# A change to a kernel

A Trainium2 kernel in raw Bass. Each change is traced through the code before it is run; then its result is given, and at the end why.

## The inputs

From the reference program:

~~~python
D_MODEL = 1024
BATCH = 1
SEQ = 1024
DEPTH = 1
D_MIX = D_MODEL
D_SSM = D_MIX // 2
SSM_GROUP = 16
N_SSM_GROUPS = D_SSM // SSM_GROUP
SSM_STATE = 64
N_DIR = 2
DT_MIN = 1e-3
DT_MAX = 1e-1
N_HEADS = 8
QK_NOPE_DIM = 64
QK_ROPE_DIM = 32
V_HEAD_DIM = 64
D_ATTN = N_HEADS * V_HEAD_DIM
Q_LORA_RANK = 256
KV_LORA_RANK = 128
ROPE_THETA = 10000.0
Q_BLOCK = 128
D_IN = D_SSM + Q_LORA_RANK + KV_LORA_RANK + QK_ROPE_DIM
N_EXPERTS = 64
TOP_K = 6
N_EXPERT_GROUPS = 8
TOPK_GROUPS = 4
D_EXPERT = 256
N_SHARED = 1
ROUTED_SCALE = 2.5
EXPERT_BLOCK = 128
DEEPNORM_ALPHA = (2 * DEPTH) ** 0.25
DEEPNORM_BETA = (8 * DEPTH) ** -0.25
LN_EPS = 1e-5
RMS_EPS = 1e-6
kernel_name = "hybrid_s5_mla_moe_deepnorm_encoder"
~~~

The reference program's inputs, by name, type and shape:

~~~text
x: float32 [1, 1024, 1024]
w_in: float32 [1, 1024, 928]
lam_re: float32 [1, 2, 32, 64]
lam_im: float32 [1, 2, 32, 64]
log_dt: float32 [1, 2, 32]
b_re: float32 [1, 2, 32, 64, 16]
b_im: float32 [1, 2, 32, 64, 16]
c_re: float32 [1, 2, 32, 16, 64]
c_im: float32 [1, 2, 32, 16, 64]
d_skip: float32 [1, 512]
w_glu: float32 [1, 512, 512]
b_glu: float32 [1, 512]
q_norm_g: float32 [1, 256]
w_uq: float32 [1, 256, 768]
kv_norm_g: float32 [1, 128]
w_ukv: float32 [1, 128, 1024]
w_o: float32 [1, 1024, 1024]
ln1_g: float32 [1, 1024]
ln1_b: float32 [1, 1024]
w_router: float32 [1, 1024, 64]
router_bias: float32 [1, 64]
we_gate: float32 [1, 64, 1024, 256]
we_up: float32 [1, 64, 1024, 256]
we_down: float32 [1, 64, 256, 1024]
ws_gate: float32 [1, 1024, 256]
ws_up: float32 [1, 1024, 256]
ws_down: float32 [1, 256, 1024]
ln2_g: float32 [1, 1024]
ln2_b: float32 [1, 1024]
~~~

## The kernel

This version passes the check below. Parts that the changes do not touch are left out, as marked.

~~~python
import math
from contextlib import ExitStack
import concourse.bass as bass
from concourse import mybir
f32 = mybir.dt.float32
i32 = mybir.dt.int32
u32 = mybir.dt.uint32
ALU = mybir.AluOpType
ACT = mybir.ActivationFunctionType
AX = mybir.AxisListType
P = 128
D = 1024
SEQ = 1024
T = 8
NC = SEQ // T
KD = D // P
D_SSM = 512
G = 32
CH = 16
# ... lines 20 to 27 left out
N_EXPERTS = 64
TOP_K = 6
EGROUPS = 8
TOP_GROUPS = 4
F = 256
KF = F // P
QD = 32
NQ = P // QD
DQUART = D // NQ
RING = 4
OVER = SEQ * TOP_K // P
# ... lines 39 to 41 left out
COLS = OVER + N_EXPERTS
ROUTED_SCALE = 2.5
ALPHA = 2.0 ** 0.25
LN_EPS = 1e-5
# ... lines 46 to 49 left out
def makers(nc, ctx, stage, held=None, side=None):
    def sb(name, shape, dt):
        return ctx.enter_context(nc.sbuf_tensor(f"{stage}_{name}", shape, dt, side=side))
    def ps(name, shape):
        return ctx.enter_context(nc.psum_tensor(f"{stage}_{name}", shape, f32))
    def sem(name):
        held.append(nc.alloc_semaphore(name=f"{stage}_{name}"))
        return held[-1]
    return sb, ps, sem
# ... lines 59 to 65 left out
        self.x_in = given["x"]
# ... lines 67 to 72 left out
        self.ws_up, self.ws_down, self.ln2_g, self.ln2_b = [given[n] for n in ("ws_up", "ws_down", "ln2_g", "ln2_b")]
        self.consts, self.out = [given[n] for n in ("consts", "out")]
class Chain:
    def __init__(self, eng, sem, base=0):
        self.eng, self.sem, self.base, self.n = eng, sem, base, 0
    def link(self, ins):
        self.n += 1
        ins.then_inc(self.sem, 1)
        self.eng.wait_ge(self.sem, self.base + self.n)
# ... lines 82 to 106 left out
def persistent(nc, ctx, k):
    sb, _, _ = makers(nc, ctx, "all")
# ... lines 109 to 123 left out
    k.part = const[:, C_PART:C_PART + 1]
# ... lines 125 to 132 left out
    k.sum_d = nc.dram_tensor("sum_d", (SEQ + P, D), f32).ap()
# ... lines 134 to 137 left out
def project(nc, k):
    DG = 2 * G
# ... lines 140 to 142 left out
    with ExitStack() as ctx:
        sb, ps, sem = makers(nc, ctx, "proj", k.held)
# ... lines 145 to 154 left out
        p_x = ps("p_x", [P, 2, KD, P])
# ... lines 156 to 158 left out
        x_in = [sem(f"x_in{t}") for t in range(T)]
        x_turned, xT_dve, xT_act = sem("x_turned"), sem("xT_dve"), sem("xT_act")
        c_done, c_read, sq_done, ms_done, rms_done = sem("c_done"), sem("c_read"), sem("sq_done"), sem("ms_done"), sem("rms_done")
        u_done, u_read, scaled, c_turned, cT_read, own = sem("u_done"), sem("u_read"), sem("scaled"), sem("c_turned"), sem("cT_read"), sem("own")
# ... lines 163 to 173 left out
        b1 = sb("b1", [P, DG, CH], f32)
        b2 = sb("b2", [P, DG, CH], f32)
# ... lines 176 to 184 left out
        block = ctx.enter_context(nc.Block())
        @block.sync
        def _(sp):
# ... lines 188 to 216 left out
        def _(pe):
            def turn_x(t):
# ... lines 219 to 222 left out
                for half in range(2):
                    for q in range(4):
                        kk = half * 4 + q
# ... lines 226 to 277 left out
        def _(act):
# ... lines 279 to 283 left out
            for t in range(T):
# ... lines 285 to 289 left out
                nc.scalar.activation(sq[:, 0:KV_RANK], c[:, t, Q_RANK:Q_RANK + KV_RANK], ACT.Square,
                                     accum_out=ssq[:, 1, t:t + 1]).then_inc(sq_done, 1)
# ... lines 292 to 303 left out
        def _(dve):
# ... lines 305 to 416 left out
def attention(nc, k):
    SCALE = DQ ** -0.5
    with ExitStack() as ctx:
        sb, ps, sem = makers(nc, ctx, "att", k.held)
# ... lines 421 to 427 left out
        bias = sb("bias", [P, 2], f32)
# ... lines 429 to 440 left out
        o_done, o_read, own = sem("o_done"), sem("o_read"), sem("own")
# ... lines 442 to 444 left out
        block = ctx.enter_context(nc.Block())
        @block.sync
        def _(sp):
            def load(h, u):
                sp.dma_start(wq[:, u], k.w_uq[0].rearrange("(k p) n -> p k n", p=P)[:, :, bass.ds(h * DQ, DQ)]).then_inc(w_in[u], 16)
                sp.dma_start(wkv[:, u, :], k.w_ukv[0][:, bass.ds(h * (NOPE + DV), NOPE + DV)]).then_inc(w_in[u], 16)
            load(0, 0)
            load(1, 1)
            with sp.Fori(1, HEADS // 2) as hh:
                for u in range(2):
                    h = hh * 2 + u
                    sp.wait_ge(part_done, (h - 1) * len(PARTS))
                    load(h, u)
        @block.tensor
        def _(pe):
# ... lines 460 to 466 left out
            def part(h, u, i, nth_weights=None, first=False):
# ... lines 468 to 525 left out
        def _(act):
# ... lines 527 to 538 left out
            def head(hh, u, following):
                h = hh * 2 + u
                for t in range(T):
                    n = h * T + t
                    act.wait_ge(biased, n + 1)
                    nc.scalar.activation(pr[:, t % 2, :], p_s[:, t % 2, :], ACT.Exp, bias=bias[:, t % 2:t % 2 + 1], scale=SCALE,
                                         accum_out=total[:, t % 4:t % 4 + 1]).then_inc(probs, 1)
# ... lines 546 to 557 left out
        def _(dve):
# ... lines 559 to 571 left out
            def finish(ch, h, t):
                dve.wait_ge(o_done, h * T + (t + 1))
                ch.link(nc.vector.reciprocal(rtotal[:, t % 2:t % 2 + 1], total[:, t % 4:t % 4 + 1]))
                nc.vector.tensor_scalar(k.o[:, t, bass.ds(h * DV, DV)], p_o[:, 0:DV], rtotal[:, t % 2:t % 2 + 1], None,
                                        ALU.mult).then_inc(o_read, 1)
# ... lines 577 to 600 left out
def s5_scan(nc, k):
    GB = 8
    NG = 2 * GB
    S = T + 1
    with ExitStack() as ctx:
        sb, ps, sem = makers(nc, ctx, "ssm", k.held)
# ... lines 607 to 630 left out
        p_y = ps("p_y", [P, 2, 4, NC])
# ... lines 632 to 635 left out
        v_done, g_done, y_done, y_kept, own, own_p = sem("v_done"), sem("g_done"), sem("y_done"), sem("y_kept"), sem("own"), sem("own_p")
        block = ctx.enter_context(nc.Block())
        NBATCH = G // GB
        @block.sync
        def _(sp):
            sp.sem_inc(y_out, 1)
            uv = k.u_d.rearrange("(g c) (j n) -> j c g n", c=CH, j=T)
            for j in range(T):
                sp.dma_start(U[j * CH:(j + 1) * CH, :, :], uv[j]).then_inc(u_in, 16)
            yv = k.ys_d.rearrange("(g c) (j n) -> j c g n", c=CH, j=T)
            with sp.Fori(0, NBATCH) as b:
                sp.wait_ge(ka_done, b + 1)
                for j in range(T):
                    sp.dma_start(kt[j * CH:(j + 1) * CH, :, :],
                                 ka[:, :, T - 1 - j:2 * T - 1 - j, :].rearrange("c g l d -> c g (l d)")).then_inc(kt_in, 16)
                sp.wait_ge(y_kept, b * 2 + 2)
                for j in range(T):
                    sp.dma_start(yv[j][:, bass.ds(b * GB, GB), :], ysb[j * CH:(j + 1) * CH, :, :]).then_inc(y_out, 16)
            sp.wait_ge(y_out, 16 * T * NBATCH + 1)
        @block.tensor
        def _(pe):
# ... lines 657 to 708 left out
        def _(act):
# ... lines 710 to 729 left out
        def _(dve):
# ... lines 731 to 762 left out
            with dve.Fori(0, NBATCH) as b:
                ch = Chain(dve, own, b * LINKS)
                def combine(out, pr, pi, x, y, op, n):
                    w = [P, GB, n, CH]
                    nc.vector.tensor_tensor(ta[:, :, 0:n, :], pr.unsqueeze(3).to_broadcast(w), x.unsqueeze(2).to_broadcast(w), ALU.mult)
                    ch.link(nc.vector.tensor_tensor(tb[:, :, 0:n, :], pi.unsqueeze(3).to_broadcast(w), y.unsqueeze(2).to_broadcast(w), ALU.mult))
                    return nc.vector.tensor_tensor(out, ta[:, :, 0:n, :], tb[:, :, 0:n, :], op)
# ... lines 770 to 779 left out
                def edges(d):
# ... lines 781 to 783 left out
                    combine(ed1[:, d * GB:(d + 1) * GB], pw[:, 0], pw[:, 1], k.e1[:, dg, :], k.c2[:, dg, :], ALU.subtract, S).then_inc(ed_done, 1)
# ... lines 785 to 787 left out
                for d in range(2):
                    dg = bass.ds(b * GB + d * G, GB)
                    pw = k.pb[:, :, dg, 1:S] if d == 0 else k.pw[:, :, dg, 0:T]
                    combine(vs[:, d * GB:(d + 1) * GB], pw[:, 0], pw[:, 1], k.b1[:, dg, :], k.b2[:, dg, :], ALU.add, T).then_inc(vs_done, 1)
# ... lines 792 to 802 left out
                dve.sem_inc(ka_done, 1)
# ... lines 804 to 806 left out
def s5_gate(nc, k):
    GELU = 2.0 * math.sqrt(2.0 / math.pi)
    with ExitStack() as ctx:
        sb, ps, sem = makers(nc, ctx, "glu", k.held)
# ... lines 811 to 819 left out
        cub, sig, s_done, z_done, z_sig, own = sem("cub"), sem("sig"), sem("s_done"), sem("z_done"), sem("z_sig"), sem("own")
        block = ctx.enter_context(nc.Block())
        @block.sync
        def _(sp):
            for m in range(4):
                rows = slice(m * P, (m + 1) * P)
                sp.dma_start(y[:, m, :], k.ys_d[rows, :]).then_inc(yu_in[m], 16)
                sp.dma_start(u[:, m, :], k.u_d[rows, :]).then_inc(yu_in[m], 16)
            sp.dma_start(w[:, :, :], k.w_glu[0].rearrange("(k p) n -> p k n", p=P)).then_inc(w_in, 16)
            sp.dma_start(k.mix_w[:, :, :], k.w_o[0].rearrange("(k p) n -> p k n", p=P)).then_inc(k.mix_w_in, 16)
            sp.dma_start(k.ws_gu[:, :, 0:F], k.ws_gate[0].rearrange("(p k) n -> p k n", k=KD)).then_inc(k.ws_in, 16)
            sp.dma_start(k.ws_gu[:, :, F:2 * F], k.ws_up[0].rearrange("(p k) n -> p k n", k=KD)).then_inc(k.ws_in, 16)
            sp.dma_start(k.ws_dn[:, :, :], k.ws_down[0].rearrange("(k p) n -> p k n", p=P)).then_inc(k.ws_in, 16)
        @block.scalar
        def _(act):
            for m in range(4):
                rows = slice(m * P, (m + 1) * P)
                act.dma_start(skip[:, m:m + 1], k.d_skip[0, rows].rearrange("(p o) -> p o", o=1)).then_inc(skip_in, 16)
            for m in range(4):
                rows = slice(m * P, (m + 1) * P)
                act.dma_start(bg[:, m:m + 1], k.b_glu[0, rows].rearrange("(p o) -> p o", o=1)).then_inc(bg_in, 16)
            for m in range(4):
                act.wait_ge(cub, m + 1)
                nc.scalar.activation(sg[:, m, :], k.sT[:, m, :], ACT.Sigmoid, scale=GELU).then_inc(sig, 1)
            act.wait_ge(bg_in, 64)
            for m in range(4):
                act.wait_ge(z_done, 2 * m + 2)
                act.wait_ge(s_done, 4)
                nc.scalar.activation(sg[:, m, :], p_z[:, m, :], ACT.Sigmoid, bias=bg[:, m:m + 1]).then_inc(z_sig, 1)
        @block.tensor
        def _(pe):
            pe.wait_ge(w_in, 16)
            for kk in range(4):
                pe.wait_ge(s_done, kk + 1)
                for m in range(4):
                    for half in range(2):
                        last = nc.tensor.matmul(p_z[:, m, half * 512:(half + 1) * 512], w[:, kk, m * P:(m + 1) * P],
                                                k.sT[:, kk, half * 512:(half + 1) * 512], start=(kk == 0), stop=(kk == 3))
                        if kk == 3:
                            last.then_inc(z_done, 1)
        @block.vector
        def _(dve):
# ... lines 862 to 876 left out
            dve.wait_ge(z_done, 8)
# ... lines 878 to 889 stand in the diff
    one = bass.ds(expert, 1)
    eng.dma_start(gate_up[:, 0, :], k.we_gate[0].rearrange("e (p k) f -> e p (k f)", k=KD)[one].rearrange("e p w -> (e p) w")).then_inc(k.gu_in[slot], 16)
    eng.dma_start(gate_up[:, 1, :], k.we_up[0].rearrange("e (p k) f -> e p (k f)", k=KD)[one].rearrange("e p w -> (e p) w")).then_inc(k.gu_in[slot], 16)
    eng.dma_start(down[:, :], k.we_down[0].rearrange("e (p k) n -> e p (k n)", k=KF)[one].rearrange("e p w -> (e p) w")).then_inc(k.dn_in[slot], 16)
def mix_norm_route(nc, k):
    with ExitStack() as ctx:
        sb, ps, sem = makers(nc, ctx, "mix", k.held)
# ... lines 897 to 899 left out
        g1 = sb("g1", [P, D], f32)
        b1 = sb("b1", [P, D], f32)
        oT = sb("oT", [P, 2, 4, P], f32)
        r = sb("r", [P, D], f32)
        stats = sb("stats", [P, 2, 6], f32)
        mv = sb("mv", [P, 2, 2], f32)
        std = sb("std", [P, 2], f32)
        rstd = sb("rstd", [P, 1], f32)
# ... lines 908 to 921 left out
        k.x1T = sb("x1T", [P, KD, SEQ], f32)
# ... lines 923 to 938 left out
        p_m = ps("p_m", [P, 2, D])
        p_x = ps("p_x", [P, KD, P])
        p_o = ps("p_o", [P, 512])
        p_log = ps("p_log", [P, 512])
        p_rank, p_log = p_o[:, 0:N_EXPERTS], p_log[:, 0:N_EXPERTS]
# ... lines 944 to 950 stand in the diff
        x_turned, xT_act, logits = sem("x_turned"), sem("xT_act"), sem("logits")
        score_done, member_done, ranked, rank_read, own = sem("score_done"), sem("member_done"), sem("ranked"), sem("rank_read"), sem("own")
        gu_done, sig_done, h_done = sem("gu_done"), sem("sig_done"), sem("h_done")
        block = ctx.enter_context(nc.Block())
        @block.sync
        def _(sp):
            sp.dma_start(g1[:, :], k.ln1_g.to_broadcast([P, D])).then_inc(ln_in, 16)
            sp.dma_start(b1[:, :], k.ln1_b.to_broadcast([P, D])).then_inc(ln_in, 16)
            sp.dma_start(w_r[:, :, :], k.w_router[0].rearrange("(p k) n -> p k n", k=KD)).then_inc(wr_in, 16)
            sp.dma_start(r_bias[:, :], k.router_bias.to_broadcast([P, N_EXPERTS])).then_inc(wr_in, 16)
# ... lines 961 to 964 left out
            for t in range(T):
                sp.wait_ge(x1_done, t + 1)
# ... lines 967 to 970 left out
            sp.dma_start(k.over_expert[0:1, :], k.expert_d[0:OVER].rearrange("(o p) -> o p", o=1)).then_inc(expert_in, 16)
            sp.wait_ge(scattered, 16 * T * TOP_K)
            sp.dma_start(entries[OVER:COLS, :, :].rearrange("b s o -> b (s o)"),
                         k.slot_d[0:N_EXPERTS * P, :].rearrange("(b s) o -> b (s o)", s=P)).then_inc(main_in, 16)
            for t in range(T):
                sp.wait_ge(x1_out[t], 16)
# ... lines 977 to 1000 stand in the diff
                                         k.slot_d.rearrange("(b s) o -> b (s o)", s=P),
                                         bass.IndirectOffsetOnAxis(ap=where_i[0:OVER, 1:2], axis=0)).then_inc(over_in, 16)
        @block.tensor
        def _(pe):
# ... lines 1005 to 1028 left out
            def turn_x(t):
                pe.wait_ge(x1_done, t + 1)
                for half in range(2):
                    for q in range(4):
                        kk = half * 4 + q
# ... lines 1034 to 1044 left out
            def rank(t):
                pe.wait_ge(member_done, t + 1)
# ... lines 1047 to 1051 left out
            turn_o(0)
            turn_o(1)
# ... lines 1054 to 1065 stand in the diff
                    turn_o(t + 3)
                if t + 2 < T:
# ... lines 1068 to 1083 stand in the diff
                nc.tensor.transpose(p_x[:, NQ + c, 0:COLS], entries[:, :, 1 + c], k.ident[0:COLS, 0:COLS])
            pe.wait_ge(spread_done, 1)
            for g in range(NQ):
                last = nc.tensor.transpose(p_x[:, g, 0:COLS], spread[:, g, :, :].rearrange("b q i -> b (q i)"), k.ident[0:COLS, 0:COLS])
            last.then_inc(table_turned, 1)
        @block.scalar
        def _(act):
            def keep_oT(t):
                act.wait_ge(o_turned, t + 1)
                nc.scalar.activation(oT[:, t % 2, :, :].rearrange("p k t -> p (k t)"), p_o[:, :], ACT.Copy).then_inc(oT_done, 1)
            def deviation(t):
                act.wait_ge(var_done, t + 1)
                nc.scalar.activation(std[:, t % 2:t % 2 + 1], mv[:, t % 2, 1:2], ACT.Sqrt).then_inc(std_done, 1)
            def gate(n):
                act.wait_ge(gu_done, n + 1)
                if n >= 2:
                    act.wait_ge(h_done, n - 1)
                nc.scalar.activation(sig[:, n % 2, :], p_m[:, n % 2, 0:512], ACT.Sigmoid).then_inc(sig_done, 1)
# ... lines 1102 to 1105 left out
            for t in range(T):
                act.wait_ge(x_turned, 2 * t + 2)
                nc.scalar.activation(k.x1T[:, :, t * P:(t + 1) * P], p_x[:, :, :], ACT.Copy).then_inc(xT_act, 1)
                if t + 3 < T:
                    keep_oT(t + 3)
                if t + 1 < T:
                    deviation(t + 1)
# ... lines 1113 to 1117 left out
            gate(3)
        @block.vector
# ... lines 1120 to 1125 stand in the diff
                    cols = slice(half * 512, (half + 1) * 512)
                    dve.wait_ge(mixed, 2 * t + half + 1)
                    nc.vector.scalar_tensor_tensor(r[:, cols], k.x[:, t, cols], ALPHA, p_m[:, t % 2, cols], ALU.mult, ALU.add).then_inc(mix_read, 1)
                dve.wait_ge(mix_read, 2 * t + 2)
                nc.vector.bn_stats(stats[:, 0, :], r[:, 0:512])
                ch.link(nc.vector.bn_stats(stats[:, 1, :], r[:, 512:D]))
# ... lines 1132 to 1143 stand in the diff
                ch.link(nc.vector.tensor_tensor(choice[:, :], sc, r_bias[:, :], ALU.add))
                for g in range(EGROUPS):
# ... lines 1146 to 1163 left out
                nc.vector.tensor_reduce(member[:, t % 2, :], hot[:, :, :].rearrange("p k e -> p e k"), AX.X, ALU.add).then_inc(member_done, 1)
# ... lines 1165 to 1170 left out
            def place(t):
                dve.wait_ge(ranked, t + 1)
                nc.vector.tensor_tensor(hots[:, :, :], hot[:, :, :], p_rank.unsqueeze(1).to_broadcast([P, TOP_K, N_EXPERTS]),
                                        ALU.mult).then_inc(rank_read, 1)
                dve.wait_ge(rank_read, t + 1)
                ch.link(nc.vector.tensor_reduce(rank[:, :], hots[:, :, :], AX.X, ALU.add))
                ch.link(nc.vector.tensor_scalar(level[:, :], rank[:, :], 1.0 / P, 0.5 / P - 0.5, ALU.mult, ALU.add))
                ch.link(nc.vector.tensor_scalar(level[:, :], level[:, :], ROUND, ROUND, ALU.add, ALU.subtract))
                ch.link(nc.vector.scalar_tensor_tensor(rank[:, :], level[:, :], float(P * (N_EXPERTS - 1)), rank[:, :], ALU.mult, ALU.add))
                ch.link(nc.vector.scalar_tensor_tensor(rank[:, :], k.picked[:, t, :], float(P), rank[:, :], ALU.mult, ALU.add))
                nc.vector.tensor_copy(k.dest[:, t * TOP_K:(t + 1) * TOP_K], rank[:, :]).then_inc(dest_done, 1)
            def hidden(n):
                out = k.s_hT[:, n % KF, n // KF * 512:(n // KF + 1) * 512]
                dve.wait_ge(sig_done, n + 1)
                ch.link(nc.vector.tensor_tensor(out, sig[:, n % 2, :], p_m[:, n % 2, 0:512], ALU.mult))
                nc.vector.tensor_tensor(out, out, p_m[:, n % 2, 512:D], ALU.mult).then_inc(h_done, 1)
            tokens = k.tok.unsqueeze(2).to_broadcast([P, T, TOP_K])
# ... lines 1188 to 1192 left out
            dve.wait_ge(blank_done, 1)
            norm(0)
# ... lines 1195 to 1200 stand in the diff
                if t == 0:
# ... lines 1202 to 1212 stand in the diff
                ch.link(nc.vector.scalar_tensor_tensor(over[:, :], p_rank, float(P * m), over[:, :], ALU.is_gt, ALU.add))
            ch.link(nc.vector.tensor_tensor_scan(over_end[:, :], k.ones[:, 0:N_EXPERTS], over[:, :], 0.0, ALU.mult, ALU.add))
            ch.link(nc.vector.tensor_scalar(le[:, :], over_end[:, :], k.part, None, ALU.is_le))
# ... lines 1216 to 1219 left out
            ch.link(nc.vector.scalar_tensor_tensor(where[:, 2:3], where[:, 2:3], -1.0, k.part, ALU.mult, ALU.add))
# ... lines 1221 to 1224 left out
            hidden(2)
            dve.wait_ge(main_in, 16)
            dve.wait_ge(over_in, 16)
# ... lines 1228 to 1236 stand in the diff
    E = N_EXPERTS
    with ExitStack() as ctx:
        sb, ps, sem = makers(nc, ctx, "moe", k.held)
        k.moe_gu = [sb(f"gu{e}", [P, 2, KD * F], f32) for e in range(RING)]
        k.moe_dn = [sb(f"dn{e}", [P, KF * D], f32) for e in range(RING)]
        k.gu_in = [sem(f"gu_in{e}") for e in range(RING)]
        k.dn_in = [sem(f"dn_in{e}") for e in range(RING)]
        xg = sb("xg", [P, 2, NQ, DQUART], f32)
        x1_quarters = k.x1_d.rearrange("n (q w) -> (n q) w", q=NQ)
        xgT = sb("xgT", [P, 2, KD, P], f32)
        sig = sb("sig", [P, 2, F], f32)
        gs = sb("gs", [P, 2, F], f32)
# ... lines 1249 to 1257 stand in the diff
        p_s = ps("p_s", [P, 2, 512])
        xg_in = [sem(f"xg_in{u}") for u in range(2)]
        y_out = sem("y_out")
        x_turned = sem("x_turned")
        gu_done = sem("gu_done")
# ... lines 1263 to 1268 left out
        y_dve = sem("y_dve")
        y_act = sem("y_act")
        idx_done = sem("idx_done")
# ... lines 1272 to 1283 stand in the diff
            with sp.Fori(1, E // RING) as ee:
                for v in range(RING):
                    e = ee * RING + v
                    sp.wait_ge(gu_done, e - (RING - 1))
                    sp.wait_ge(y_done, e * 2 - (2 * RING - 2))
                    load_expert(sp, k, v, e)
            def load_over(j, v):
                expert = sp.value_load(k.over_expert[0:1, bass.ds(j, 1)], min_val=0, max_val=E - 1)
                sp.wait_ge(gu_done, j + (E - (RING - 1)))
                sp.wait_ge(y_done, j * 2 + (2 * E - (2 * RING - 2)))
# ... lines 1294 to 1299 left out
            with sp.Fori(1, OVER // RING) as round_, sp.If(n_over > round_ * RING):
                for v in range(RING):
                    with sp.If(n_over > round_ * RING + v):
                        load_over(round_ * RING + v, v)
# ... lines 1304 to 1322 stand in the diff
                pool.wait_ge(y_dve, n + 1)
# ... lines 1324 to 1346 stand in the diff
            with pool.If(n_over > 0):
                scatter(E, 0, 0)
            for j in range(1, 4):
                with pool.If(n_over > j):
                    gather(E + j, j, j % 2, j, free=E + j - 1)
                    scatter(E + j, j % 2, j)
            with pool.Fori(1, OVER // 4) as round_, pool.If(n_over > round_ * 4):
                for v in range(4):
                    j = round_ * 4 + v
                    with pool.If(n_over > j):
                        gather(j + E, j, v % 2, v, free=j + (E - 1))
                        scatter(j + E, v % 2, v)
            pool.wait_ge(y_out, n_over * 16 + 16 * E)
            pool.sem_inc(all_out, 1)
        @block.tensor
        def _(pe):
            def gate_up(n, c):
# ... lines 1364 to 1366 left out
                for kk in range(KD):
                    last = nc.tensor.matmul(p_gu[:, u, :], xgT[:, u, kk, :], k.moe_gu[v][:, :, kk * F:(kk + 1) * F],
                                            start=(kk == 0), stop=(kk == KD - 1))
                last.then_inc(gu_done, 1)
# ... lines 1371 to 1376 left out
            def down(n, c, first=False):
# ... lines 1378 to 1380 left out
                if not first:
                    pe.wait_ge(y_dve, e)
                    pe.wait_ge(y_act, e)
# ... lines 1384 to 1414 left out
            with pe.Fori(0, OVER // RING) as round_, pe.If(n_over > round_ * RING):
                for v in range(RING):
                    with pe.If(n_over > round_ * RING + v):
                        gate_up(round_, v + E)
                        turn_h(round_, v + E)
                        down(round_, v + E)
        @block.scalar
        def _(act):
# ... lines 1423 to 1453 stand in the diff
            def turn_x(e, u, gathered, free):
                dve.wait_ge(xg_in[u], gathered)
                if free is not None:
                    dve.wait_ge(gu_done, free)
                nc.vector.transpose(xgT[:, u].rearrange("p k (g i) -> p g k i", g=NQ),
                                    xg[:, u].rearrange("p g (j k) -> p g k j", k=KD)).then_inc(x_turned, 1)
            def hidden(e, u):
                dve.wait_ge(sig_done, e + 1)
                nc.vector.tensor_tensor(gs[:, u, :], sig[:, u, :], p_gu[:, u, 0:F], ALU.mult).then_inc(gs_done, 1)
                dve.wait_ge(gs_done, e + 1)
                nc.vector.tensor_tensor(h[:, u, :], gs[:, u, :], p_gu[:, u, F:2 * F], ALU.mult).then_inc(h_done, 1)
# ... lines 1465 to 1475 stand in the diff
                nc.vector.scalar_tensor_tensor(k.x[:, t, cols], k.x[:, t, cols], ALPHA, p_s[:, n % 2, :], ALU.mult, ALU.add).then_inc(s_read, 1)
                if n == 2 * T - 4:
                    turn_x(0, 0, LANDED, None)
            turn_x(1, 1, LANDED, None)
            hidden(0, 0)
# ... lines 1481 to 1503 stand in the diff
                    j = round_ * 4 + v
                    with dve.If(n_over > j):
# ... lines 1506 to 1583 stand in the diff
        persistent(nc, ctx, k)
        shared = ctx.enter_context(ExitStack())
        with ExitStack() as mixers:
            with ExitStack() as states:
                sb, _, _ = makers(nc, states, "states", side="right")
                k.b1, k.b2, k.c1, k.c2, k.e1, k.f2 = [sb(n, [P, 2 * G, CH], f32) for n in ("b1", "b2", "c1", "c2", "e1", "f2")]
# ... lines 1590 to 1593 left out
                with ExitStack() as latents:
                    sb, _, _ = makers(nc, latents, "latents", side="right")
# ... lines 1596 to 1599 left out
                    mixer_tile, _, _ = makers(nc, mixers, "mixers")
                    k.o = mixer_tile("o", [P, T, 512], f32)
                    attention(nc, k)
# ... lines 1603 to 1610 stand in the diff
            k.ws_in = sem("ws_in")
            with ExitStack() as mix_weights:
                sb, _, sem = makers(nc, mix_weights, "mix", k.late, side="right")
                k.mix_w = sb("w_o", [P, KD, D], f32)
                k.ws_gu = sb("gu", [P, KD, 2 * F], f32)
                k.mix_w_in = sem("w_o_in")
                s5_gate(nc, k)
                hand_back(nc, k.held)
# ... lines 1619 to 1625 stand in the diff
def kernel(**inputs):
# ... lines 1627 to 1642 left out
~~~

## The check

Each version is built for the chip and then run in the instruction-level simulator with its race detector on. The run must end, and the outputs must be finite and agree with the reference within bounds. A version can fail by a data race, a semaphore race, a deadlock, NaN or inf, wrong values, a read of memory that it has not written, or a refusal by the build. The simulator fills memory that was never written with NaN and refuses most reads of bytes that still belong to an earlier tile.

## Change 1, to the kernel above

~~~diff
--- before.py
+++ after.py
@@ -878,12 +878,11 @@
             for m in range(4):
                 dve.wait_ge(z_sig, m + 1)
                 ch.link(nc.vector.tensor_tensor(k.sT[:, m, :], k.sT[:, m, :], sg[:, m, :], ALU.mult))
-def shared_gate_up(nc, k, n, sums):
+def shared_gate_up(nc, k, n, part, sums):
     half, f = n // KF, n % KF
-    for part in range(2):
-        for kk in range(KD):
-            last = nc.tensor.matmul(sums[:, part * 512:(part + 1) * 512], k.ws_gu[:, kk, part * F + f * P:part * F + (f + 1) * P],
-                                    k.x1T[:, kk, half * 512:(half + 1) * 512], start=(kk == 0), stop=(kk == KD - 1))
+    for kk in range(KD):
+        last = nc.tensor.matmul(sums[:, part * 512:(part + 1) * 512], k.ws_gu[:, kk, part * F + f * P:part * F + (f + 1) * P],
+                                k.x1T[:, kk, half * 512:(half + 1) * 512], start=(kk == 0), stop=(kk == KD - 1))
     return last
 def load_expert(eng, k, slot, expert):
     gate_up, down = k.moe_gu[slot], k.moe_dn[slot]
@@ -944,7 +943,7 @@
         wr_in, ln_in = sem("wr_in"), sem("ln_in")
         blank_done, blank_d, dest_done, scattered = sem("blank_done"), sem("blank_d"), sem("dest_done"), sem("scattered")
         where_done, expert_d, expert_in, over_in = sem("where_done"), sem("expert_d"), sem("expert_in"), sem("over_in")
-        main_in, spread_done, table_turned, scaled = sem("main_in"), sem("spread_done"), sem("table_turned"), sem("scaled")
+        main_in, spread_done, table_turned = sem("main_in"), sem("spread_done"), sem("table_turned")
         x1_out = [sem(f"x1_out{t}") for t in range(T)]
         o_turned, oT_done, mixed, mix_read = sem("o_turned"), sem("oT_done"), sem("mixed"), sem("mix_read")
         var_done, std_done, x1_done = sem("var_done"), sem("std_done"), sem("x1_done")
@@ -977,24 +976,15 @@
             sp.wait_ge(expert_in, 16)
         @block.gpsimd
         def _(pool):
-            def shift(t):
-                pool.wait_ge(scaled, t + 1)
-                nc.gpsimd.tensor_tensor(k.x[:, t, :], r[:, :], b1[:, :], ALU.add).then_inc(x1_done, 1)
             def scatter(t):
                 pool.wait_ge(dest_done, t + 1)
                 for q in range(TOP_K):
                     n = t * TOP_K + q
                     nc.gpsimd.indirect_dma_start(k.slot_d[:, :], bass.IndirectOffsetOnAxis(ap=k.dest[:, n:n + 1], axis=0),
                                                  k.entry[:, t, q, :], None).then_inc(scattered, 16)
-            pool.wait_ge(ln_in, 32)
             pool.wait_ge(blank_d, 16 * (BLOCKS // P))
-            shift(0)
-            for t in range(T):
-                if t + 1 < T:
-                    shift(t + 1)
-                if t:
-                    scatter(t - 1)
-            scatter(T - 1)
+            for t in range(T):
+                scatter(t)
             pool.wait_ge(where_done, 1)
             pool.wait_ge(scattered, 16 * T * TOP_K)
             nc.gpsimd.indirect_dma_start(entries[0:OVER, :, :].rearrange("b s o -> b (s o)"), None,
@@ -1054,12 +1044,14 @@
             mix(0)
             turn_o(2)
             mix(1)
-            def shared(n):
+            def shared(n, part):
                 if n == 0:
                     pe.wait_ge(k.ws_in, 48)
                 if n >= 2:
                     pe.wait_ge(h_done, n - 1)
-                shared_gate_up(nc, k, n, p_m[:, n % 2, :]).then_inc(gu_done, 1)
+                last = shared_gate_up(nc, k, n, part, p_m[:, n % 2, :])
+                if part:
+                    last.then_inc(gu_done, 1)
             for t in range(T):
                 turn_x(t)
                 if t + 3 < T:
@@ -1068,16 +1060,19 @@
                     mix(t + 2)
                 else:
                     pe.wait_ge(mix_read, 2 * t + 2)
-                    shared(t + 2 - T)
+                    shared(t + 2 - T, 0)
                 if t:
                     rank(t - 1)
                 route(t)
-            shared(2)
+                if t + 2 >= T:
+                    shared(t + 2 - T, 1)
             pe.wait_ge(rank_read, T - 1)
             rank(T - 1)
             pe.wait_ge(rank_read, T)
             nc.tensor.matmul(p_rank, k.ones, seen[:, T % 2, :], start=True, stop=True).then_inc(ranked, 1)
-            shared(3)
+            for n in range(2, 4):
+                for part in range(2):
+                    shared(n, part)
             pe.wait_ge(main_in, 16)
             pe.wait_ge(over_in, 16)
             for c in range(2):
@@ -1120,6 +1115,7 @@
         def _(dve):
             ch = Chain(dve, own)
             def norm(t):
+                xt = k.x[:, t, :]
                 if t:
                     dve.wait_ge(x1_done, t)
                 for half in range(2):
@@ -1132,12 +1128,12 @@
                 ch.link(nc.vector.bn_aggr(mv[:, t % 2, :], stats[:, :, :].rearrange("p a b -> p (a b)")))
                 ch.link(nc.vector.tensor_scalar(mv[:, t % 2, 1:2], mv[:, t % 2, 1:2], LN_EPS, None, ALU.add))
                 nc.vector.tensor_copy(rstd[:, :], mv[:, t % 2, 1:2]).then_inc(var_done, 1)
+                if t == 0:
+                    dve.wait_ge(ln_in, 32)
+                ch.link(nc.vector.scalar_tensor_tensor(r[:, :], r[:, :], mv[:, t % 2, 0:1], g1[:, :], ALU.subtract, ALU.mult))
                 dve.wait_ge(std_done, t + 1)
                 ch.link(nc.vector.reciprocal(rstd[:, :], std[:, t % 2:t % 2 + 1]))
-                ch.link(nc.vector.tensor_scalar(r[:, :], r[:, :], mv[:, t % 2, 0:1], rstd[:, 0:1], ALU.subtract, ALU.mult))
-                if t == 0:
-                    dve.wait_ge(ln_in, 32)
-                nc.vector.tensor_tensor(r[:, :], r[:, :], g1[:, :], ALU.mult).then_inc(scaled, 1)
+                nc.vector.scalar_tensor_tensor(xt, r[:, :], rstd[:, 0:1], b1[:, :], ALU.mult, ALU.add).then_inc(x1_done, 1)
             def route(t):
                 sc = score[:, t % 2, :]
                 dve.wait_ge(score_done, t + 1)
@@ -1195,6 +1191,8 @@
             for t in range(T):
                 if t + 1 < T:
                     norm(t + 1)
+                if t == T - 1:
+                    hidden(0)
                 if t:
                     place(t - 1)
                 route(t)
@@ -1202,11 +1200,8 @@
                     ch.link(nc.vector.tensor_copy(seen[:, 1, :], member[:, 0, :]))
                 else:
                     ch.link(nc.vector.tensor_tensor(seen[:, (t + 1) % 2, :], seen[:, t % 2, :], member[:, t % 2, :], ALU.add))
-                if t == T - 1:
-                    dve.sem_inc(member_done, 1)
-                    hidden(0)
+            place(T - 1)
             hidden(1)
-            place(T - 1)
             dve.wait_ge(ranked, T + 1)
             ch.link(nc.vector.tensor_scalar(over[:, :], p_rank, float(P), None, ALU.is_gt))
             for m in range(2, LEVELS):
@@ -1228,9 +1223,9 @@
             nc.vector.tensor_copy(spread[:, :, :, :], entries[:, :, 0].rearrange("b (g i) -> b g i", g=NQ)
                                   .unsqueeze(2).to_broadcast([COLS, NQ, NQ, QD])).then_inc(spread_done, 1)
             dve.wait_ge(table_turned, 1)
-            ch.link(nc.vector.tensor_scalar(k.block_tok[:, :, :].rearrange("p b g -> p g b"), p_x[:, 0:NQ, 0:COLS],
+            ch.link(nc.vector.tensor_scalar(k.block_idx[:, :, 0:NQ].rearrange("p b g -> p g b"), p_x[:, 0:NQ, 0:COLS],
                                             float(NQ), k.quad, ALU.mult, ALU.add))
-            ch.link(nc.vector.tensor_copy(k.block_dst[:, :], p_x[:, NQ, 0:COLS]))
+            ch.link(nc.vector.tensor_copy(k.block_idx[:, :, NQ], p_x[:, NQ, 0:COLS]))
             ch.link(nc.vector.tensor_copy(k.block_w[:, :], p_x[:, NQ + 1, 0:COLS]))
             hidden(3)
 def moe_experts(nc, k):
@@ -1249,9 +1244,15 @@
         h = sb("h", [P, 2, F], f32)
         hT = sb("hT", [P, 2, KF, P], f32)
         y = sb("y", [P, 2, D], f32)
-        idx = sb("idx", [P, 2, NQ], i32)
-        dst = sb("dst", [P, 4, 1], i32)
-        wgt = sb("wgt", [P, 4, 1], f32)
+        idx = sb("idx", [P, 4, NQ + 1], i32)
+        g2 = sb("g2", [P, D], f32)
+        b2 = sb("b2", [P, D], f32)
+        junk = sb("junk", [P, D], f32)
+        tot = sb("tot", [P, 2, T], f32)
+        nmean = sb("nmean", [P, T], f32)
+        var = sb("var", [P, T], f32)
+        std = sb("std", [P, T], f32)
+        rstd = sb("rstd", [P, T], f32)
         p_gu = ps("p_gu", [P, 2, 2 * F])
         p_h = ps("p_h", [P, 512])
         p_y = ps("p_y", [P, D])
@@ -1272,12 +1273,17 @@
         wiped = sem("wiped")
         idx_seen, y_taken, all_out = sem("idx_seen"), sem("y_taken"), sem("all_out")
         s_done, s_read = sem("s_done"), sem("s_read")
-        sum_out = sem("sum_out")
+        sum_out, ln_in, own = sem("sum_out"), sem("ln2_in"), sem("ln2_own")
+        sum_in = [sem(f"sum_in{t}") for t in range(T)]
+        added, mean_done, squared, var_done = sem("added"), sem("mean_done"), sem("squared"), sem("var_done")
+        std_done, out_done, out_sent = sem("std_done"), sem("out_done"), sem("out_sent")
         block = ctx.enter_context(nc.Block())
         @block.sync
         def _(sp):
             for e in range(RING):
                 load_expert(sp, k, e, e)
+            sp.dma_start(g2[:, :], k.ln2_g.to_broadcast([P, D])).then_inc(ln_in, 16)
+            sp.dma_start(b2[:, :], k.ln2_b.to_broadcast([P, D])).then_inc(ln_in, 16)
             for t in range(T):
                 sp.wait_ge(s_read, 2 * t + 2)
                 sp.dma_start(k.sum_d[t * P:(t + 1) * P, :], k.x[:, t, :]).then_inc(sum_out, 16)
@@ -1304,19 +1310,25 @@
             sp.wait_ge(k.gu_in[0], 32 * (E // RING + 1))
             sp.wait_ge(k.dn_in[0], 16 * (E // RING + 1))
             sp.wait_ge(xg_in[0], 16 * NQ * (E // 2 + 1))
+            sp.wait_ge(all_out, 1)
+            for t in range(T):
+                sp.dma_start(k.x[:, t, :], k.sum_d[t * P:(t + 1) * P, :]).then_inc(sum_in[t], 16)
+            out = k.out[0].rearrange("(c j) d -> j c d", j=T)
+            for t in range(T):
+                sp.wait_ge(out_done, t + 1)
+                sp.dma_start(out[t], k.x[:, t, :]).then_inc(out_sent, 16)
+            sp.wait_ge(out_sent, 16 * T)
         @block.gpsimd
         def _(pool):
             def gather(n, col, u, c, free=None):
                 if free is not None:
                     pool.wait_ge(x_turned, free)
-                nc.gpsimd.tensor_copy(dst[:, c, :], k.block_dst[:, bass.ds(col, 1)]).then_inc(idx_done, 1)
-                nc.gpsimd.tensor_copy(wgt[:, c, :], k.block_w[:, bass.ds(col, 1)]).then_inc(idx_done, 1)
-                nc.gpsimd.tensor_copy(idx[:, u, :], k.block_tok[:, bass.ds(col, 1), :].rearrange("p b g -> p (b g)")).then_inc(idx_done, 1)
-                pool.wait_ge(idx_done, n * 3 + 3)
+                nc.gpsimd.tensor_copy(idx[:, c, :], k.block_idx[:, bass.ds(col, 1), :].rearrange("p b g -> p (b g)")).then_inc(idx_done, 1)
+                pool.wait_ge(idx_done, n + 1)
                 pool.sem_inc(idx_seen, 1)
                 for g in range(NQ):
                     nc.gpsimd.indirect_dma_start(xg[:, u, g, :], None, x1_quarters,
-                                                 bass.IndirectOffsetOnAxis(ap=idx[:, u, g:g + 1], axis=0),
+                                                 bass.IndirectOffsetOnAxis(ap=idx[:, c, g:g + 1], axis=0),
                                                  bounds_check=NQ * SEQ - 1, oob_is_err=False).then_inc(xg_in[u], 16)
             def scatter(n, u, c, first=False):
                 pool.wait_ge(y_act, n + 1)
@@ -1324,23 +1336,23 @@
                 if not first:
                     pool.wait_ge(y_out, n * 16)
                 pool.sem_inc(y_taken, 1)
-                nc.gpsimd.indirect_dma_start(k.sum_d[:, :], bass.IndirectOffsetOnAxis(ap=dst[:, c, :], axis=0),
+                nc.gpsimd.indirect_dma_start(k.sum_d[:, :], bass.IndirectOffsetOnAxis(ap=idx[:, c, NQ:NQ + 1], axis=0),
                                              y[:, u, :], None, compute_op=ALU.add).then_inc(y_out, 16)
             nc.gpsimd.memset(xg[:, :, :, :], 0.0).then_inc(wiped, 1)
             pool.wait_ge(wiped, 1)
             gather(0, OVER, 0, 0)
             gather(1, OVER + 1, 1, 1)
             gather(2, OVER + 2, 0, 2, free=1)
+            gather(3, OVER + 3, 1, 3, free=2)
             pool.wait_ge(sum_out, 16 * T)
             scatter(0, 0, 0, first=True)
-            gather(3, OVER + 3, 1, 3, free=2)
-            scatter(1, 1, 1)
             with pool.Fori(0, E // 4 - 1) as ee:
                 for v in range(4):
                     e = ee * 4 + v
                     gather(e + 4, ee * 4 + (OVER + 4 + v), v % 2, v, free=e + 3)
-                    scatter(e + 2, v % 2, (v + 2) % 4)
+                    scatter(e + 1, (v + 1) % 2, (v + 1) % 4)
             gather(E, 0, 0, 0, free=E - 1)
+            scatter(E - 3, 1, 1)
             scatter(E - 2, 0, 2)
             scatter(E - 1, 1, 3)
             n_over = pool.value_load(k.n_over[0:1, 0:1], min_val=0, max_val=OVER)
@@ -1423,31 +1435,48 @@
             def gate(e, u):
                 act.wait_ge(gu_done, e + 1)
                 nc.scalar.activation(sig[:, u, :], p_gu[:, u, 0:F], ACT.Sigmoid).then_inc(sig_done, 1)
-            def keep_y(e, u, c, sent=True):
+            def keep_y(e, u, col, sent=True):
                 act.wait_ge(y_done, e * 2 + 1)
                 if sent:
                     act.wait_ge(y_out, e * 16 - 16)
-                nc.scalar.activation(y[:, u, 0:512], p_y[:, 0:512], ACT.Copy, scale=wgt[:, c, :]).then_inc(y_act, 1)
+                nc.scalar.activation(y[:, u, 0:512], p_y[:, 0:512], ACT.Copy, scale=k.block_w[:, bass.ds(col, 1)]).then_inc(y_act, 1)
             gate(0, 0)
             gate(1, 1)
-            keep_y(0, 0, 0, sent=False)
+            keep_y(0, 0, OVER, sent=False)
             gate(2, 0)
-            keep_y(1, 1, 1, sent=False)
+            keep_y(1, 1, OVER + 1, sent=False)
             with act.Fori(0, E // 4 - 1) as ii:
                 for v in range(4):
                     i = ii * 4 + v + 2
                     gate(i + 1, (v + 1) % 2)
-                    keep_y(i, v % 2, (v + 2) % 4)
+                    keep_y(i, v % 2, ii * 4 + (OVER + 2 + v))
             gate(E - 1, 1)
-            keep_y(E - 2, 0, 2)
-            keep_y(E - 1, 1, 3)
+            keep_y(E - 2, 0, OVER + E - 2)
+            keep_y(E - 1, 1, OVER + E - 1)
             n_over = act.value_load(k.n_over[0:1, 0:1], min_val=0, max_val=OVER)
             with act.Fori(0, OVER // 4) as round_, act.If(n_over > round_ * 4):
                 for v in range(4):
                     j = round_ * 4 + v
                     with act.If(n_over > j):
                         gate(j + E, v % 2)
-                        keep_y(j + E, v % 2, v)
+                        keep_y(j + E, v % 2, j)
+            def square(t):
+                act.wait_ge(mean_done, t + 1)
+                nc.scalar.activation(junk[:, :], k.x[:, t, :], ACT.Square, bias=nmean[:, t:t + 1],
+                                     accum_out=tot[:, 1, t:t + 1]).then_inc(squared, 1)
+            def deviation(t):
+                act.wait_ge(var_done, t + 1)
+                nc.scalar.activation(std[:, t:t + 1], var[:, t:t + 1], ACT.Sqrt).then_inc(std_done, 1)
+            for t in range(T):
+                act.wait_ge(sum_in[t], 16)
+                if t:
+                    act.wait_ge(squared, t)
+                nc.scalar.activation(junk[:, :], k.x[:, t, :], ACT.Copy, accum_out=tot[:, 0, t:t + 1]).then_inc(added, 1)
+                act.wait_ge(added, t + 1)
+                if t:
+                    deviation(t - 1)
+                square(t)
+            deviation(T - 1)
         @block.vector
         def _(dve):
             LANDED = 16 * NQ
@@ -1465,11 +1494,11 @@
             def keep_hT(e, u):
                 dve.wait_ge(h_turned, e + 1)
                 nc.vector.tensor_copy(hT[:, u, :, :].rearrange("p k t -> p (k t)"), p_h[:, 0:KF * P]).then_inc(hT_done, 1)
-            def keep_y(e, u, c, sent=True):
+            def keep_y(e, u, col, sent=True):
                 dve.wait_ge(y_done, e * 2 + 2)
                 if sent:
                     dve.wait_ge(y_out, e * 16 - 16)
-                nc.vector.tensor_scalar(y[:, u, 512:D], p_y[:, 512:D], wgt[:, c, :], None, ALU.mult).then_inc(y_dve, 1)
+                nc.vector.tensor_scalar(y[:, u, 512:D], p_y[:, 512:D], k.block_w[:, bass.ds(col, 1)], None, ALU.mult).then_inc(y_dve, 1)
             for n in range(2 * T):
                 t, cols = n // 2, slice(n % 2 * 512, (n % 2 + 1) * 512)
                 dve.wait_ge(s_done, n + 1)
@@ -1481,23 +1510,23 @@
             keep_hT(0, 0)
             turn_x(2, 0, 2 * LANDED, 1)
             hidden(1, 1)
-            keep_y(0, 0, 0, sent=False)
+            keep_y(0, 0, OVER, sent=False)
             keep_hT(1, 1)
             turn_x(3, 1, 2 * LANDED, 2)
             hidden(2, 0)
-            keep_y(1, 1, 1, sent=False)
+            keep_y(1, 1, OVER + 1, sent=False)
             keep_hT(2, 0)
             with dve.Fori(0, E // 4 - 1) as ii:
                 for v in range(4):
                     i, u = ii * 4 + v + 2, v % 2
                     turn_x(i + 2, u, ii * (2 * LANDED) + (v // 2 + 3) * LANDED, i + 1)
                     hidden(i + 1, 1 - u)
-                    keep_y(i, u, (v + 2) % 4)
+                    keep_y(i, u, ii * 4 + (OVER + 2 + v))
                     keep_hT(i + 1, 1 - u)
             hidden(E - 1, 1)
-            keep_y(E - 2, 0, 2)
+            keep_y(E - 2, 0, OVER + E - 2)
             keep_hT(E - 1, 1)
-            keep_y(E - 1, 1, 3)
+            keep_y(E - 1, 1, OVER + E - 1)
             n_over = dve.value_load(k.n_over[0:1, 0:1], min_val=0, max_val=OVER)
             with dve.Fori(0, OVER // 4) as round_, dve.If(n_over > round_ * 4):
                 for v in range(4):
@@ -1506,78 +1535,27 @@
                         turn_x(j + E, v % 2, round_ * (2 * LANDED) + (E // 2 + v // 2 + 1) * LANDED, j + (E - 1))
                         hidden(j + E, v % 2)
                         keep_hT(j + E, v % 2)
-                        keep_y(j + E, v % 2, v)
-def combine(nc, k):
-    with ExitStack() as ctx:
-        sb, ps, sem = makers(nc, ctx, "comb", k.held)
-        g2 = sb("g2", [P, D], f32)
-        b2 = sb("b2", [P, D], f32)
-        xn = sb("xn", [P, T, D], f32)
-        stats = sb("stats2", [P, 2, 2, 6], f32)
-        mv = sb("mv2", [P, T, 2], f32)
-        var = sb("var2", [P, T], f32)
-        std = sb("std2", [P, T], f32)
-        rstd = sb("rstd2", [P, T], f32)
-        nbias = sb("nbias2", [P, T], f32)
-        ln_in, own, var_done, std_done = sem("ln2_in"), sem("c_own"), sem("var_done2"), sem("std_done2")
-        x_in = [sem(f"sum_in{t}") for t in range(T)]
-        shift_done, normed, scaled, out_done, out_sent = sem("shift_done"), sem("normed"), sem("scaled2"), sem("out_done"), sem("out_sent")
-        block = ctx.enter_context(nc.Block())
-        @block.sync
-        def _(sp):
-            for t in range(T):
-                sp.dma_start(k.x[:, t, :], k.sum_d[t * P:(t + 1) * P, :]).then_inc(x_in[t], 16)
-            out = k.out[0].rearrange("(c j) d -> j c d", j=T)
-            for t in range(T):
-                sp.wait_ge(out_done, t + 1)
-                sp.dma_start(out[t], xn[:, t, :]).then_inc(out_sent, 16)
-            sp.wait_ge(out_sent, 16 * T)
-        @block.gpsimd
-        def _(pool):
-            pool.wait_ge(ln_in, 32)
-            for t in range(T):
-                pool.wait_ge(scaled, t + 1)
-                nc.gpsimd.tensor_tensor(xn[:, t, :], xn[:, t, :], b2[:, :], ALU.add).then_inc(out_done, 1)
-        @block.scalar
-        def _(act):
-            def normalize(t):
-                act.wait_ge(shift_done, t + 1)
-                nc.scalar.activation(xn[:, t, :], k.x[:, t, :], ACT.Identity, bias=nbias[:, t:t + 1], scale=rstd[:, t:t + 1]).then_inc(normed, 1)
-            act.dma_start(g2[:, :], k.ln2_g.to_broadcast([P, D])).then_inc(ln_in, 16)
-            act.dma_start(b2[:, :], k.ln2_b.to_broadcast([P, D])).then_inc(ln_in, 16)
-            for t in range(T):
-                act.wait_ge(var_done, t + 1)
-                nc.scalar.activation(std[:, t:t + 1], var[:, t:t + 1], ACT.Sqrt).then_inc(std_done, 1)
-                if t:
-                    normalize(t - 1)
-            normalize(T - 1)
-        @block.vector
-        def _(dve):
+                        keep_y(j + E, v % 2, j)
             ch = Chain(dve, own)
+            def center(t):
+                dve.wait_ge(added, t + 1)
+                nc.vector.tensor_scalar(nmean[:, t:t + 1], tot[:, 0, t:t + 1], -1.0 / D, None, ALU.mult).then_inc(mean_done, 1)
+                if t == 0:
+                    dve.wait_ge(ln_in, 32)
             def spread(t):
-                dve.wait_ge(x_in[t], 16)
-                nc.vector.bn_stats(stats[:, t % 2, 0, :], k.x[:, t, 0:512])
-                ch.link(nc.vector.bn_stats(stats[:, t % 2, 1, :], k.x[:, t, 512:D]))
-                ch.link(nc.vector.bn_aggr(mv[:, t, :], stats[:, t % 2, :, :].rearrange("p a b -> p (a b)")))
-                nc.vector.tensor_scalar(var[:, t:t + 1], mv[:, t, 1:2], LN_EPS, None, ALU.add).then_inc(var_done, 1)
-            def shift(t):
+                dve.wait_ge(squared, t + 1)
+                nc.vector.tensor_scalar(var[:, t:t + 1], tot[:, 1, t:t + 1], 1.0 / D, LN_EPS, ALU.mult, ALU.add).then_inc(var_done, 1)
+                ch.link(nc.vector.scalar_tensor_tensor(k.x[:, t, :], k.x[:, t, :], nmean[:, t:t + 1], g2[:, :], ALU.add, ALU.mult))
+            def finish(t):
                 dve.wait_ge(std_done, t + 1)
                 ch.link(nc.vector.reciprocal(rstd[:, t:t + 1], std[:, t:t + 1]))
-                nc.vector.scalar_tensor_tensor(nbias[:, t:t + 1], mv[:, t, 0:1], -1.0, rstd[:, t:t + 1], ALU.mult, ALU.mult).then_inc(shift_done, 1)
-            def scale(t):
-                dve.wait_ge(normed, t + 1)
-                nc.vector.tensor_tensor(xn[:, t, :], xn[:, t, :], g2[:, :], ALU.mult).then_inc(scaled, 1)
-            for t in range(T):
+                nc.vector.scalar_tensor_tensor(k.x[:, t, :], k.x[:, t, :], rstd[:, t:t + 1], b2[:, :], ALU.mult, ALU.add).then_inc(out_done, 1)
+            for t in range(T):
+                center(t)
+                if t:
+                    finish(t - 1)
                 spread(t)
-                if t >= 1:
-                    shift(t - 1)
-                if t == 2:
-                    dve.wait_ge(ln_in, 32)
-                if t >= 2:
-                    scale(t - 2)
-            shift(T - 1)
-            scale(T - 2)
-            scale(T - 1)
+            finish(T - 1)
 def build(nc, k):
     with ExitStack() as ctx:
         k.held, k.late = [], []
@@ -1603,8 +1581,7 @@
                 s5_scan(nc, k)
             k.sT = mixer_tile("sT", [P, 4, SEQ], f32)
             sb, _, sem = makers(nc, shared, "shared", k.late, side="right")
-            k.block_tok = sb("block_tok", [P, COLS, NQ], i32)
-            k.block_dst = sb("block_dst", [P, COLS], i32)
+            k.block_idx = sb("block_idx", [P, COLS, NQ + 1], i32)
             k.block_w = sb("block_w", [P, COLS], f32)
             k.ws_dn = sb("dn", [P, KF, D], f32)
             k.s_hT = sb("hT", [P, KF, SEQ], f32)
@@ -1619,7 +1596,6 @@
                 mix_norm_route(nc, k)
         moe_experts(nc, k)
         shared.close()
-        combine(nc, k)
 _INS = ['x', 'w_in', 'lam_re', 'lam_im', 'log_dt', 'b_re', 'b_im', 'c_re', 'c_im', 'd_skip', 'w_glu', 'b_glu',
         'q_norm_g', 'w_uq', 'kv_norm_g', 'w_ukv', 'w_o', 'ln1_g', 'ln1_b', 'w_router', 'router_bias',
         'we_gate', 'we_up', 'we_down', 'ws_gate', 'ws_up', 'ws_down', 'ln2_g', 'ln2_b']
~~~

### Trace

**Step 1, the hunks.**
- `shared_gate_up` takes one `part`.
- The mix stage drops `scaled`, and Pool loses `shift`.
- PE splits `shared` into halves on `p_m[:, n % 2]` and reorders the tail.
- `norm` becomes two `scalar_tensor_tensor` ops, and DVE writes `k.x` and increments `x1_done`.
- `hidden(0)` and `place(T - 1)` move, and `sem_inc(member_done)` goes.
- `block_tok` and `block_dst` merge into `block_idx` [P, COLS, 5].
- In moe, `idx` becomes [P, 4, 5], while `dst` and `wgt` go. The scatter trails one trip further back.
- `keep_y` reads `k.block_w` directly.
- `combine` is folded into the moe block with `sum_in`, `added`, `squared` and others.

**Step 2, norm.** Does anything read `r` or `mv` too early? The first STT is linked and runs after the linked `bn_aggr`. `g1` and `b1` sit behind `dve.wait_ge(ln_in, 32)`. The `rstd` copy finishes before ACT passes `var_done`, so `std_done` orders the reciprocal after it. The final STT writes `k.x[:, t]` after `mix_read` 2t+2 was waited. `norm(t+1)` waits `x1_done` t+1 before it rewrites `r`. The algebra ((r-mean)·g1)·rstd + b1 is unchanged. The increments still total T.

**Step 3, PE halves.** At t=6, `shared(0, 0)` waits `mix_read` 14, which covers every read of `p_m[:, 0]`. At t=7, `shared(1, 0)` waits 16. Only part 1 increments `gu_done`, giving 1..4. `shared(2, ...)` waits `h_done` 1 and `shared(3, ...)` waits 2, for both parts.

**Step 4, does `hidden(0)` before `place(6)` deadlock?** It needs `sig_done` 1, hence `gu_done` 1, hence PE's `route(6)` and `shared(0, 1)`. Those need `norm(6)` and `place(5)` at most, both earlier on DVE. If ACT places `gate(0)` after its loop, it also needs PE's `route(7)`. Before that PE needs `norm(7)` and `rank(6)`; `rank(6)` needs `member_done` 7 from `route(6)`, issued at t=6. The cycle does not form from the printed lines; the body of `route` on PE is left out.

**Step 5, the removed `member_done` increment.** The last matmul reads `seen[:, 0, :]`. DVE writes it under `ch.link` at t=7, then `place(T - 1)` increments `rank_read` to 8. `pe.wait_ge(rank_read, T)` carries that order. The later `hidden(1)` waits `sig_done` 2, fed by `shared(1, 1)`, which is issued before the rank tail.

**Step 6, Pool in mix.** Scatter t waits `dest_done` t+1, and `k.x` is no longer its concern. Nothing else printed waited on `scaled`.

**Step 7, block_idx.** The output view [P, 4, COLS] with step 5 matches `p_x[:, 0:NQ, 0:COLS]`, and column NQ receives the destination. All five columns are written before moe. The scale operands `k.block_w[:, ds(col, 1)]` are [P, 1] fp32 SBUF pointers. For i=2 the column is OVER+2, and for i=61 it is OVER+61; both agree with the gathers.

**Step 8, are `idx` slots free when rewritten?** One slot now has two DMA readers: the gather's offsets `idx[:, c, g:g + 1]` and the scatter's `idx[:, c, NQ:NQ + 1]`. Gather n writes slot n % 4 with `tensor_copy(idx[:, c, :], ...)`, a write that includes column NQ.

First trip, e=0, v=0. Pool has issued gathers 0..3, then `scatter(0, 0, 0, first=True)`. Next comes `gather(4, ..., 0, 0, free=3)`, whose only wait before the copy is `x_turned` 3. That value comes from DVE's turns 0, 1, 2. It shows gather 0 landed, through `xg_in[0]` at 2·LANDED. It says nothing of `y_out`: `turn_x(2)` precedes even `keep_y(0)`. The copy into slot 0 is thus issued while scatter 0 may be in flight. `pool.wait_ge(y_out, 16)` appears only in `scatter(1)`, after the copy.

**Step 9, middle and last trips.** At e=20, scatter 20 was issued in the previous trip, and gather 24 writes slot 0. It waits `x_turned` 23. Before `turn_x(22)` DVE passed `keep_y(19)`, which waited `y_out` 288, so scatters 0..17 are complete. Scatter 20 completes at 336, which no wait has covered. In the tail, the loop ends with `scatter(60, 0, 0)`, and `gather(E, 0, 0, 0, ...)` rewrites slot 0 before `scatter(61)` waits `y_out` 976.

The earlier order issued scatter e+1, with its wait `y_out` (e+1)·16, before gather e+4. There scatter e had finished before its slot was touched.

**Step 10, does queue order close it?** The Trainium skill has the Q7 cores generate SWDGE descriptors, and says consecutive Pool instructions are no barrier between cores. A copy's cores may therefore write partitions whose offsets another core still reads. The only ordering it gives for a DMA is the completion semaphore. It does not say when an indirect DMA has consumed its offsets, nor how the detector dates that read. If that read counted as finished at issue, this place would be clean. `y_taken` is raised before the scatter, so it does not help.

**Step 11, the y buffers.** `keep_y(i)` waits `y_out` 16(i-1), so scatter i-2 is done before `y[:, u]` is rewritten. Gather e+4 needs only turn e+2, which relies on scatters up to e-3, all issued. No deadlock follows.

**Step 12, the final norm.** Pool waits `sum_out` and all of `y_out` before `all_out`, so reloading `k.x` is ordered. `junk` is guarded by `added` and `squared`. DVE's in-place STT follows `squared` t+1. `finish(t-1)` waits `std_done` t, which ACT issues before `square(t)`, and its `var_done` t came from `spread(t-1)`. The sums yield the mean and a centred variance. `g2` and `b2` are behind `ln_in` 32 at t=0. The moe tiles grow by roughly 12 KiB; persistent sizes are left out, so no total can be formed.

**Step 13, weighing.** The mix changes and the final norm hold on the printed lines. The exposed place is slot 0 of `idx`: gather 4's copy overwrites column NQ while scatter 0 is not known complete, and this repeats every trip. The forecast is a data race on `idx`, with the remaining doubt being whether the offset read counts until completion.

Verdict before the run: it fails with a data race (chance of passing: 36 in 100).

### Result

The version failed with a data race.

~~~text
RaceCondition: Single-core race (core 0)
WRITE(moe_idx) without proper synchronization with prior op READ(moe_idx) that updates moe_y_out to 16, but this WRITE only waited on moe_y_out >= 0 since its last clear or decrement (64 increments before that are not counted).
Prior Instruction I-5630 :  PL DMACopy out=[dt.float32@sum_d_set:[[1024, 1152], [1, 1024]]] in=[dt.float32@moe_y_set:[[2048, 128], [1, 1024]], dt.int32@moe_idx_set+4:[[20, 128], [1, 1]], R[Pool_last_index_5628]] queue=qPoolDynamic mode=Copy oob_is_err=True cce_op=AluOpType.add single_packet=False ant_dge_precooked=False  update:S[moe_y_out]+=16
Current Instruction I-5641 :  PL TensorCopy out=[dt.int32@moe_idx_set:[[20, 128], [1, 5]]] in=[dt.int32@shared_block_idx_set:R[Pool_tmp_5648][[560, 128], [1, 5]]]  update:S[moe_idx_done]++1
~~~

## Trying a fix

Step 8 of the trace found this. Instruction I-5630 is scatter 0, reading column NQ of `moe_idx` (offset +4) and raising `moe_y_out` to 16. I-5641 is gather 4's five-column copy, whose wait covers only `moe_y_out >= 0`. Step 9's later and tail rewrites, including `gather(E, ...)`, share the fault.

~~~diff
--- before.py
+++ after.py
@@ -1350,6 +1350,8 @@
                 for v in range(4):
                     e = ee * 4 + v
+                    pool.wait_ge(y_out, e * 16 + 16)
                     gather(e + 4, ee * 4 + (OVER + 4 + v), v % 2, v, free=e + 3)
                     scatter(e + 1, (v + 1) % 2, (v + 1) % 4)
+            pool.wait_ge(y_out, 16 * (E - 3))
             gather(E, 0, 0, 0, free=E - 1)
             scatter(E - 3, 1, 1)
~~~

Gather e+4 now starts after scatter e completes, and gather 64 after scatter 60 reaches 976. Each awaited scatter is already issued, and its `keep_y` needs no later gather, so no cycle forms. The overflow gathers already follow a scatter whose wait covers their slot. Waits add no storage or counts. The gather still precedes scatter e+1. The remaining doubt is the new final normalisation, which the first fault may have kept from being checked. Chance of passing: 84 in 100.

The patched version passed the check.

The run confirms that the race on `idx` is gone and that the final normalisation passes the check; the patched version was not run on a chip. The patch cures the fault: each added wait covers exactly the last scatter that read the slot. It gives up the overlap of scatter e with gather e+4, but keeps that gather ahead of `scatter(e + 1)`. The tail's wait was not tested alone; that it is needed follows from the rule, since `scatter(60, 0, 0)` reads slot 0 just before `gather(E, 0, 0, 0, ...)` rewrites it.

## Why change 1 failed

The deciding rule, as the check applies it: a scatter's read of its offsets counts until its `y_out` increment is known to have landed, so here, with no drain between them, a copy over those offsets first needs a wait that covers that increment. The message showed this for slot 0.

Before the change `scatter(1, 1, 1)` stood ahead of the loop, and in the loop `scatter(e + 2)` trailed its gather. Their waits protected the slots of `dst`, which rotated over four slots as `idx` does now. So the later scatter took the protection away, and not the merging of `dst` into `idx`.

Harm on a chip is unclear. The Trainium skill's GPSIMD page says consecutive Pool instructions are no barrier between Q7 cores, which leaves the time of the offset read open.

The trace in hindsight. Step 8 decided it and holds, as do the numbers of step 9. Pool's own wait in `scatter(20)`, for 320, is tighter than the 288 that step 9 takes from DVE, but still leaves scatter 20 open.

The results settle step 10's doubt for the checker: the offset read counts until completion. They do not settle it for the chip. Step 4 rested partly on left-out lines of ACT's loop and PE's `route`. Step 12 left the space total open; the patched version, which adds no tile, built and passed.

To carry over. When a DMA that reads a rotating buffer is moved later against the rewrites of that buffer, find, for each slot rewrite, the completion wait, direct or through another engine, that covers the last DMA reading that slot. A wait on the gather's consumer does not cover a scatter issued after that gather, unless what the consumer itself had waited for covers that scatter.
